# Residual layer: recurrent-convolution mixer, SwiGLU, gated per-layer embedding, final norm

A Trainium2 kernel in Tile, and a series of changes to it. Each change is traced through the code, then its result is given.

The kernel runs one layer in five phases: embedding product with normalisation, a streamed input projection with recurrence and convolution, the output projection, a streamed SwiGLU product, and the down projection with a gated embedding and a final norm. Each fp32 operand of a product is split into a high and a low F32R part, TensorE multiplies them in three matmuls, and in the input, output, SwiGLU and down projections seven block products replace eight in the Strassen-Winograd manner. Every product and transpose writes a bank of the single PSUM tag `ps`, which has 8 slots; ScalarE and VectorE empty the banks, and DMA moves weights and intermediates. Tile derives the semaphores from tile accesses and gives slots in the order of first writes within a tag. In the first two phases `in_turn` adds NoSync edges that fix the order of some TensorE groups.

## The inputs

The reference program's inputs, by name, type and shape:

~~~text
x: float32 [1, 1024, 1024]
p: float32 [1, 1, 1024, 256]
g_mix: float32 [1, 1024]
w_in: float32 [1, 1024, 7168]
conv4_w: float32 [1, 4, 1024]
conv4_b: float32 [1, 1024]
w_rg_r: float32 [1, 4, 256, 256]
b_rg_r: float32 [1, 4, 256]
w_rg_i: float32 [1, 4, 256, 256]
b_rg_i: float32 [1, 4, 256]
lru_lambda: float32 [1, 1024]
conv3_w: float32 [1, 3, 1024]
w_out: float32 [1, 1024, 1024]
g_ffn: float32 [1, 1024]
w_gate_up: float32 [1, 1024, 5632]
w_down: float32 [1, 2816, 1024]
g_ple: float32 [1, 1024]
w_ple_gate: float32 [1, 1024, 1024]
w_ple: float32 [1, 256, 1024]
g_final: float32 [1024]
~~~

## The kernel

This version passes the check below.

~~~python
from contextlib import ExitStack, nullcontext
import numpy as np
import concourse.bass as bass
import concourse.tile as tile
from concourse import mybir
from concourse.masks import make_identity
from concourse._compat import with_exitstack
F32 = mybir.dt.float32
F32R = mybir.dt.float32r
BF16 = mybir.dt.bfloat16
AF = mybir.ActivationFunctionType
ALU = mybir.AluOpType
P = 128
T = 1024
D = 1024
H = 512
DFF = 2816
NF = DFF // P
EPS = 1e-6
LEAD = 4
C_W4, C_B4, C_BR, C_BI, C_LAM, C_W3, C_GM, C_GF, C_GP, NCST = 0, 32, 40, 48, 56, 64, 88, 96, 104, 112
RX, RY, CB, CC, CX, GR, GC = range(7)
SECTION_ORDER = (RX, CC, CX, CB, GC, GR, RY)
PAIRS = [(h, s) for h in range(4) for s in SECTION_ORDER]
@with_exitstack
def kernel_body(ctx, tc, x, pT, w_in, w_gu, w_rg, w_out, w_down, w_pg, w_ple, cst, g_fin, out):
    nc = tc.nc
    def pool(st, name, bufs):
        return st.enter_context(tc.tile_pool(name=name, bufs=bufs, reuse_waits="tile"))
    cp = ctx.enter_context(tc.tile_pool(name="cp", bufs=1))
    ops = ctx.enter_context(tc.tile_pool(name="ops", bufs=7))
    sm = ctx.enter_context(tc.tile_pool(name="sm", bufs=2))
    ctx.enter_context(tc.tile_pool(name="line", bufs=1)).tile([P, 80], F32, name="line")
    pp = ctx.enter_context(tc.tile_pool(name="pp", bufs=8, space=bass.MemoryType.PSUM))
    m_d = tc.dram_tile([D, T], F32, name="m_d")
    act_d = tc.dram_tile([DFF, T], F32, name="act_d")
    x2_d = tc.dram_tile([T, D], F32, name="x2_d")
    x3_d = tc.dram_tile([T, D], F32, name="x3_d")
    pe_d = tc.dram_tile([T, D], F32, name="pe_d")
    def bank(name):
        return pp.tile([P, H], F32, tag="ps", name=name)
    def sooner(n):
        return tc.high_priority(offset=n) if n else nullcontext()
    ident = cp.tile([P, P], F32, name="ident")
    make_identity(nc, ident)
    cs = cp.tile([P, NCST], F32, name="cs")
    negc = cp.tile([P, 8], F32, name="negc")
    posc = cp.tile([P, 8], F32, name="posc")
    def col(c):
        return cs[:, c:c + 1]
    def split(hi, lo, src):
        nc.scalar.copy(hi, src)
        nc.vector.tensor_sub(lo, src, hi.bitcast(F32))
    def op_of(pieces, name):
        t = ops.tile([P, 2, 4, H], F32R, tag="op", name=name)
        k = 0
        for q in pieces:
            n = q.shape[1]
            split(t[:, 0, k:k + n], t[:, 1, k:k + n], q)
            k += n
        return t
    def each(fn, out, a, b):
        for o, i, j in zip(out, a, b):
            fn(o, i, j)
        return out
    add, sub = nc.vector.tensor_add, nc.vector.tensor_sub
    def halves(t, nk=4):
        return [t[:, 0:2], t[:, 2:nk]]
    def mm(ps, lhs, rhs, first, last, start):
        return [nc.tensor.matmul(ps, lhs(i), rhs(j), start=start and first and n == 0,
                                 stop=last and n == 2, skip_group_check=not start)
                for n, (i, j) in enumerate(((1, 0), (0, 1), (0, 0)))]
    def in_turn(groups):
        for a, b in zip(groups, groups[1:]):
            tc.add_manual_dep(b[0].ins, a[-1].ins.name,
                              mybir.DependencyInfo(mybir.DependencyClass.NoSync, mybir.DependencyReason.DATA),
                              reason="order of TensorE")
    def squares(ss, n, piece, jp):
        junk = jp.tile([P, D], BF16, tag="junk", name="junk", bufs=1)
        nc.scalar.activation(junk[:, :piece.shape[1]], piece, AF.Square, accum_out=ss[:, n:n + 1])
    root = [None]
    def rstd(ss, nb):
        v = sm.tile([P, nb], F32, name="rv")
        total = ss[:, 0:nb]
        for n in range(nb, ss.shape[1], nb):
            add(v, total, ss[:, n:n + nb])
            total = v
        nc.vector.tensor_scalar(out=v, in0=total, scalar1=1.0 / D, scalar2=EPS, op0=ALU.mult, op1=ALU.add)
        s = sm.tile([P, nb], F32, name="rs")
        root[0] = nc.scalar.sqrt(s, v)
        y = sm.tile([P, nb], F32, name="ry")
        nc.vector.reciprocal(y, s)
        t = sm.tile([P, nb], F32, name="rt")
        nc.vector.tensor_mul(t, y, y)
        nc.vector.scalar_tensor_tensor(out=t, in0=t, scalar=-0.5, in1=v, op0=ALU.mult, op1=ALU.mult)
        z = sm.tile([P, nb], F32, name="rz")
        nc.vector.scalar_tensor_tensor(out=z, in0=t, scalar=1.5, in1=y, op0=ALU.add, op1=ALU.mult)
        return z
    def scale_rows(xt, y, spread):
        for b in range(4):
            if spread:
                nc.vector.tensor_scalar_mul(xt[b], xt[b], y[:, b:b + 1])
            else:
                nc.scalar.activation(xt[b], xt[b], AF.Copy, scale=y[:, b:b + 1])
    turned = []
    def transposed(xt, kk):
        ps = bank("tp")
        turned.append([nc.tensor.transpose(ps[:, b * P:(b + 1) * P], xt[b][:, kk * P:(kk + 1) * P], ident)
                       for b in range(4)])
        return ps
    def norm_half(xt, ss, gc, piece, spread):
        scale_rows(xt, rstd(ss, 4), spread)
        quarters = []
        for kh in range(2):
            q = [piece(), piece()]
            for k in range(4):
                kk = 4 * kh + k
                ps = transposed(xt, kk)
                dst = q[k // 2][:, k % 2]
                if spread and k % 2:
                    nc.vector.tensor_scalar_mul(dst, ps, col(gc + kk))
                else:
                    nc.scalar.activation(dst, ps, AF.Copy, scale=col(gc + kk))
            quarters.append(q)
        return quarters
    def right_operands(r11, r21, xt, ss, gc, piece, held=0):
        o = [op_of(r11, "b11"), op_of(r21, "b21")]
        banks = [bank("X") for _ in range(held)]
        for t in banks:
            nc.vector.memset(t[:, 0:1], 0.0)
        scale_rows(xt, rstd(ss, 4), True)
        second = []
        for kh in range(2):
            q = [piece(), piece()]
            for k in range(4):
                kk = 4 * kh + k
                ps = transposed(xt, kk)
                t = r11[k // 2][:, k % 2]
                nc.vector.scalar_tensor_tensor(out=t, in0=ps, scalar=col(gc + kk), in1=t,
                                               op0=ALU.mult, op1=ALU.subtract)
                nc.scalar.activation(q[k // 2][:, k % 2], ps, AF.Copy, scale=col(gc + kk))
            second.append(q)
            o.append(op_of(r11, "t%d" % (kh + 1)))
        r12, r22 = second
        with tc.high_priority(offset=-160):
            t3 = op_of(each(sub, r12, r22, r12), "t3")
            o.append(op_of(r22, "b22"))
            o.append(t3)
            o.append(op_of(each(sub, r21, r21, r11), "t4"))
        return o, banks
    def stream_pools(st):
        return {n: pool(st, n, bufs) for n, bufs in (("w1", 4), ("w2", 4), ("ws", 2), ("wp", 5), ("ev", 4), ("e0", LEAD), ("wq", 2))}
    def stream(pools, srcs, hops, banks, take, pump=lambda: None, ahead=2, made=None, turns=None):
        n_pairs = len(srcs)
        order = (1, 2, 6, 5, 7, 3, 4)
        lead = min(LEAD, n_pairs)
        seq = [(q, i) for q in range(lead) for i in (1, 2)]
        slots = []
        for q in range(n_pairs):
            base = 5 * q if q < lead else 5 * (lead - 1) + 7 * (q - lead + 1)
            slots += [(base + 2 * n, q, i) for n, i in enumerate(order) if n > 1 or q >= lead]
        seq += [(q, i) for _, q, i in sorted(slots)]
        parts, dma = {}, [None]
        def part(q, i, j):
            if (q, i, j) not in parts:
                t = pools["w%d" % i].tile([P, 4, P], F32, tag="w", name="part")
                dma[0] = nc.sync.dma_start(out=t, in_=srcs[q][i - 1][:, 4 * (j - 1):4 * j])
                parts[q, i, j] = t
            return parts[q, i, j]
        def source(q, i):
            if i < 3:
                s = part(q, 1, i)
                if q < lead:
                    del parts[q, 1, i]
                return (s,)
            if i == 6:
                a11, a12, a21, a22 = (part(q, *ij) for ij in ((1, 1), (1, 2), (2, 1), (2, 2)))
                s1 = parts[q, 0, 0] = pools["ws"].tile([P, 4, P], F32, tag="ws", name="s1")
                add(s1, a21, a22)
                sub(a21, a11, a21)
                sub(a11, s1, a11)
                sub(a12, a12, a11)
            return (parts.pop((q, *{6: (1, 1), 5: (0, 0), 7: (2, 1), 3: (1, 2), 4: (2, 2)}[i])),)
        def high(s, k):
            t = pools["wq" if k >= 2 * lead and k % 7 > 4 else "wp"].tile([P, 2, 4, P], F32R, tag="wop", name="wop")
            nc.scalar.copy(t[:, 0], s)
            return t, s
        def low(t, s):
            sub(t[:, 1], s, t[:, 0].bitcast(F32))
            return t
        ready = [list(seq), [], [], []]
        def advance(n):
            for j, (fn, by) in reversed(list(enumerate(((source, 2), (high, 1), (low, 0))))):
                k = n + ahead + by
                if 0 <= k < len(seq):
                    with sooner(200 if k < 2 * lead else 0):
                        ready[j + 1].append(fn(*ready[j][k], *((k,) if j == 1 else ())))
        def keep(ps, name):
            t = pools["ev"].tile([P, H], F32, tag="ev", name=name)
            with tc.high_priority(offset=200):
                nc.scalar.copy(t, ps)
            return t
        right = dict(zip((1, 2, 5, 6, 3, 7, 4), hops))
        for n in range(-ahead - 2, 0):
            advance(n)
        X, Y, s1, p5, u2 = {}, {}, {}, {}, {}
        for n, (q, i) in enumerate(seq):
            advance(n)
            w = ready[3][n]
            if i == 1:
                ps = X[q] = banks.pop(0) if banks else bank("X")
            elif i == 2:
                ps = bank("Z")
            elif i == 5:
                ps = Y[q] = bank("Y")
            else:
                ps = (Y if i == 3 else X)[q]
            r = right[i]
            front = made is not None and n < 2 * lead
            with sooner(150 if front else 0):
                g = []
                for k in range(4):
                    g += mm(ps, lambda s: w[:, s, k, :], lambda s: r[:, s, k, :], k == 0, k == 3, i in (1, 2, 5))
            if front:
                made.append(g)
                if n == 2 * lead - 1:
                    in_turn(turns(made))
            if i == 1:
                s1[q] = keep(ps, "s1")
            elif i == 2:
                take(q)(0, 0, ps, s1.pop(q))
            elif i == 5:
                p5[q] = keep(ps, "p5")
            elif i == 6:
                u2[q] = keep(ps, "u2")
            elif i == 3:
                take(q)(0, 1, ps, u2.pop(q))
            elif i == 7:
                take(q)(1, 1, ps, p5.pop(q))
            else:
                take(q)(1, 0, ps, None)
            pump()
        return dma[0].ins
    def deferred(work=()):
        due, count = [], [0]
        def later(n, fn):
            if n:
                due.append((count[0] + n, fn))
            else:
                fn()
        def pump():
            count[0] += 1
            now = [fn for n, fn in due if n <= count[0]]
            due[:] = [(n, fn) for n, fn in due if n > count[0]]
            for fn in now:
                fn()
            if work and next(work[0], False) is False:
                work.pop(0)
        def flush():
            while due or work:
                pump()
        return later, pump, flush
    def outer(a, b, s1, nk, acc, after=lambda i: None, mid=lambda: None):
        def prep(i):
            if i == 1:
                return op_of(a[0, 0], "a11"), op_of(b[0, 0], "b11")
            if i == 2:
                return op_of(a[0, 1], "a12"), op_of(b[1, 0], "b21")
            if i == 5:
                each(add, s1, a[1, 0], a[1, 1])
                each(sub, b[0, 0], b[0, 1], b[0, 0])
                return op_of(s1, "s1"), op_of(b[0, 0], "t1")
            if i == 6:
                each(sub, a[1, 0], a[0, 0], a[1, 0])
                each(sub, a[0, 0], s1, a[0, 0])
                each(sub, b[0, 0], b[1, 1], b[0, 0])
                return op_of(a[0, 0], "s2"), op_of(b[0, 0], "t2")
            if i == 3:
                each(sub, a[0, 1], a[0, 1], a[0, 0])
                return op_of(a[0, 1], "s4"), op_of(b[1, 1], "b22")
            if i == 7:
                each(sub, b[0, 1], b[1, 1], b[0, 1])
                return op_of(a[1, 0], "s3"), op_of(b[0, 1], "t3")
            each(sub, b[1, 0], b[1, 0], b[0, 0])
            return op_of(a[1, 1], "a22"), op_of(b[1, 0], "t4")
        order = (1, 2, 5, 6, 3, 7, 4)
        gives = {1: (0, 0), 2: (0, 0), 5: (1, 1), 6: (0, 1), 3: (0, 1), 7: (1, 1), 4: (1, 0)}
        queue = [prep(1), prep(2)]
        X = [bank("X") for _ in range(4)]
        Y = None
        for n, i in enumerate(order):
            ao, bo = queue.pop(0)
            if 0 < n < 5:
                queue.append(prep(order[n + 2]))
            if i == 2:
                banks = [bank("Z") for _ in range(4)]
            elif i == 5:
                banks = Y = [bank("Y") for _ in range(4)]
            else:
                banks = Y if i == 3 else X
            for tb in range(4):
                for k in range(nk):
                    mm(banks[tb], lambda s: ao[:, s, k, tb * P:(tb + 1) * P], lambda s: bo[:, s, k, :],
                       k == 0, k == nk - 1, i in (1, 2, 5))
                with tc.high_priority(offset=250):
                    acc(gives[i][0] * 4 + tb, gives[i][1], banks[tb])
            after(i)
            if i == 1:
                mid()
                queue.append(prep(5))
    def load(pieces, src, r0, c0, eng=nc.sync):
        for q in pieces:
            n = q.shape[1]
            eng.dma_start(out=q, in_=src[r0:r0 + n * P, c0:c0 + H].rearrange("(k p) t -> p k t", p=P))
            r0 += n * P
    class Frame:
        def __init__(self, st, name, nq):
            self.pq = pool(st, name + "q", nq)
            self.pb = pool(st, name + "b", 4)
            self.pj = pool(st, name + "j", 1)
            self.pa = pool(st, name + "a", 4)
            self.pr = pool(st, name + "r", 4)
        def q(self, name, nk=4):
            return halves(self.pq.tile([P, 4, H], F32, tag="q", name=name), nk)
        def xs(self, name="xt"):
            return [(self.pa if b < 4 else self.pb).tile([P, D], F32, tag="x", name=name) for b in range(8)]
        def r(self):
            return self.pr.tile([P, 2, H], F32, tag="r", name="r")
        def r_late(self):
            return self.pa.tile([P, 2, H], F32, tag="x", name="r_late")
    def x_pieces():
        for half, dh in ((0, 0), (1, 1), (0, 1), (1, 0)):
            for b in range(4 * half, 4 * half + 4):
                yield b, dh
    def load_x(src, xt, part=None):
        for b, dh in x_pieces():
            nc.sync.dma_start(out=xt[b][:, dh * H:(dh + 1) * H], in_=src[b * P:(b + 1) * P, dh * H:(dh + 1) * H])
    def stats():
        return [sm.tile([P, 8], F32, name="ss") for _ in range(2)]
    def residual(xt, ss, fr, last, store):
        def acc(b, dh, ps):
            piece = xt[b][:, dh * H:(dh + 1) * H]
            add(piece, ps, piece)
        def after(i):
            if not last:
                return
            half, dh = {3: (0, 1), 7: (1, 1), 4: (1, 0)}.get(i, (None, None))
            if half is None:
                return
            if i == 3:
                for b in range(4):
                    squares(ss[0], b, xt[b][:, 0:H], fr.pj)
                    nc.sync.dma_start(out=store[b * P:(b + 1) * P, 0:H], in_=xt[b][:, 0:H])
            for b in range(4 * half, 4 * half + 4):
                piece = xt[b][:, dh * H:(dh + 1) * H]
                squares(ss[half], 4 * dh + b % 4, piece, fr.pj)
                nc.sync.dma_start(out=store[b * P:(b + 1) * P, dh * H:(dh + 1) * H], in_=piece)
        return acc, after
    with ExitStack() as st:
        fr = Frame(st, "p0", 5)
        warm = sm.tile([P, 1], F32, name="warm", bufs=1)
        nc.vector.memset(warm, 1.0)
        nc.scalar.sqrt(warm, warm)
        prow, wple = fr.q("prow"), fr.q("wple")
        pl, wl = (ops.tile([P, 2, 4, H], F32R, tag="op", name=n) for n in ("o_p", "o_wple"))
        for h in range(2):
            for k in range(2):
                for t, o, src in ((prow, pl, pT), (wple, wl, w_ple)):
                    nc.sync.dma_start(out=t[h][:, k], in_=src[k * P:(k + 1) * P, h * H:(h + 1) * H])
                    split(o[:, 0, 2 * h + k], o[:, 1, 2 * h + k], t[h][:, k])
        xt = fr.xs()
        xt = xt[4:] + xt[:4]
        for b in range(8):
            nc.sync.dma_start(out=xt[b], in_=x[b * P:(b + 1) * P, :])
            if b == 0:
                nc.sync.dma_start(out=cs, in_=cst)
        ss = stats()
        plg = []
        def ple(dh, tbs, wide=False):
            banks = {tb: bank("ple") for tb in tbs} if wide else {}
            steps = [(tb, k) for k in range(2) for tb in tbs] if wide else [(tb, k) for tb in tbs for k in range(2)]
            for tb, k in steps:
                ps = banks[tb] if wide else banks.setdefault(tb, bank("ple")) if k == 0 else banks[tb]
                c = (tb % 4) * P
                g = mm(ps, lambda s: pl[:, s, 2 * (tb // 4) + k, c:c + P], lambda s: wl[:, s, 2 * dh + k, :],
                       k == 0, k == 1, True)
                plg.append(g)
                if k == 0:
                    continue
                t = fr.pj.tile([P, H], F32, tag="peo", name="peo", bufs=2)
                (nc.vector.tensor_copy if dh == 0 and tb < 4 else nc.scalar.copy)(t, ps)
                nc.sync.dma_start(out=pe_d[tb * P:(tb + 1) * P, dh * H:(dh + 1) * H], in_=t)
        ple(0, range(4), True)
        ple(0, range(4, 8))
        ple(1, range(4))
        for b in range(4):
            squares(ss[0], b, xt[b], fr.pj)
        r11, r21 = norm_half(xt[0:4], ss[0][:, 0:4], C_GM, fr.r, True)
        ple(1, range(4, 8))
        for b in range(4):
            squares(ss[1], b, xt[4 + b], fr.pj)
        spare = []
        def r_late():
            if not spare:
                t = ops.tile([P, 2, 4, H], F32, tag="op", name="r_late")
                spare.extend(halves(t[:, 1]) + halves(t[:, 0]))
            return spare.pop()
        hops, banks = right_operands(r11, r21, xt[4:8], ss[1][:, 0:4], C_GM, r_late)
    with ExitStack() as st:
        sp = stream_pools(st)
        wp = sp["wp"]
        zp = pool(st, "zp", 7)
        tp = pool(st, "tp", 6)
        store = {}
        def ztile(name, early=False):
            return (sp["e0"].tile([P, 544], F32, tag="z", name=name)[:, 0:H + 4] if early
                    else zp.tile([P, H + 4], F32, tag="z", name=name))
        def ttile(name):
            return tp.tile([P, H], F32, tag="t", name=name)
        def gathered(dst, psum, sb):
            with tc.high_priority(offset=200):
                if sb is None:
                    nc.scalar.copy(dst, psum)
                else:
                    add(dst, psum, sb)
        def halo(sec, h, blk, width):
            a, b = store[sec, h, blk, 0], store[sec, h, blk, 1]
            nc.vector.memset(a[:, 4 - width:4], 0.0)
            nc.vector.tensor_copy(b[:, 4 - width:4], a[:, H + 4 - width:H + 4])
        def both(sec, h, blk):
            return (sec, h, blk, 0) in store and (sec, h, blk, 1) in store
        def recurrence(h):
            prev = [None, None]
            for half in range(2):
                xc, xo, rw, raw, gates, a = [], [], [], [], {}, []
                for blk in range(2):
                    c = 2 * h + blk
                    t = ttile("xc")
                    nc.scalar.activation(t, store[RX, h, blk, half][:, 4:H + 4], AF.Identity,
                                         scale=col(C_W4 + 24 + c), bias=col(C_B4 + c))
                    xc.append(t)
                for g in range(2):
                    t = sp["w2"].tile([P, 2, 256], F32, tag="w", name="rg_raw")
                    nc.sync.dma_start(out=t, in_=w_rg[h][:, g])
                    raw.append(t)
                def gate_high(g):
                    t = wp.tile([P, 2, 2, 256], F32R, tag="wop", name="rg_w")
                    nc.scalar.copy(t[:, 0], raw[g])
                    rw.append(t)
                def gate_low(g):
                    sub(rw[g][:, 1], raw[g], rw[g][:, 0].bitcast(F32))
                def gate_mm(g):
                    for blk in range(2):
                        ps = gates[blk, g] = bank("rg")
                        for it in range(2):
                            mm(ps, lambda s: rw[g][:, s, it, blk * P:(blk + 1) * P], lambda s: xo[it][:, s],
                               it == 0, it == 1, True)
                def gate_out(g):
                    for blk in range(2):
                        t = ttile("gate")
                        nc.scalar.activation(t, gates[blk, g], AF.Sigmoid, bias=col((C_BR, C_BI)[g] + 2 * h + blk))
                        gates[blk, g] = t
                yield
                for blk in range(2):
                    c = 2 * h + blk
                    xr, t = store.pop((RX, h, blk, half)), xc[blk]
                    for k in (2, 1, 0):
                        nc.vector.scalar_tensor_tensor(out=t, in0=xr[:, k + 1:k + 1 + H], scalar=col(C_W4 + 8 * k + c),
                                                       in1=t, op0=ALU.mult, op1=ALU.add)
                gate_high(0)
                yield
                for blk in range(2):
                    t = wp.tile([P, 2, H], F32R, tag="wop", name="xo")
                    nc.scalar.copy(t[:, 0], xc[blk])
                    xo.append(t)
                gate_low(0)
                yield
                for blk in range(2):
                    sub(xo[blk][:, 1], xc[blk], xo[blk][:, 0].bitcast(F32))
                gate_high(1)
                yield
                gate_mm(0)
                gate_low(1)
                yield
                gate_out(0)
                gate_mm(1)
                yield
                gate_out(1)
                for blk in range(2):
                    c = 2 * h + blk
                    r = gates[blk, 0]
                    t = ttile("a")
                    nc.scalar.activation(t, r, AF.Exp, scale=negc[:, c:c + 1])
                    nc.scalar.activation(r, r, AF.Tanh, scale=posc[:, c:c + 1])
                    a.append(t)
                yield
                squared = [bank("m2"), bank("m2")]
                for blk in range(2):
                    nc.vector.tensor_mul(xc[blk], xc[blk], gates[blk, 1])
                    nc.scalar.activation(squared[blk], a[blk], AF.Square)
                yield
                for blk in range(2):
                    r = gates[blk, 0]
                    nc.vector.scalar_tensor_tensor(out=r, in0=squared[blk], scalar=1.0, in1=r,
                                                   op0=ALU.add, op1=ALU.mult)
                yield
                for blk in range(2):
                    nc.scalar.sqrt(gates[blk, 0], gates[blk, 0])
                yield
                for blk in range(2):
                    nc.vector.tensor_mul(xc[blk], xc[blk], gates[blk, 0])
                    hs = ztile("hs", True)[:, 0:H]
                    nc.vector.tensor_tensor_scan(out=hs, data0=a[blk], data1=xc[blk],
                                                 initial=0.0 if half == 0 else prev[blk][:, H - 1:H],
                                                 op0=ALU.mult, op1=ALU.add)
                    prev[blk] = hs
                    store["h", h, blk, half] = hs
                yield
        def softplus():
            lam = cs[:, C_LAM:C_LAM + 8]
            def tiny(name):
                return sm.tile([P, 8], F32, name=name, bufs=1)
            neg, e, s, q, w = tiny("neg"), tiny("e"), tiny("s"), tiny("q"), tiny("w")
            nc.vector.tensor_scalar_mul(neg, lam, -1.0)
            nc.vector.tensor_tensor(out=w, in0=neg, in1=lam, op=ALU.max)
            with tc.issue_after(root[0].ins):
                nc.scalar.activation(e, w, AF.Exp, scale=-1.0)
            nc.vector.tensor_scalar_add(q, e, 2.0)
            nc.vector.reciprocal(q, q)
            nc.vector.tensor_mul(s, e, q)
            nc.vector.tensor_mul(q, s, s)
            nc.vector.memset(w, 1.0 / 19)
            for n in (17, 15, 13, 11, 9, 7, 5, 3, 1):
                nc.vector.tensor_mul(w, w, q)
                nc.vector.tensor_scalar_add(w, w, 1.0 / n)
            nc.vector.tensor_mul(w, w, s)
            nc.vector.tensor_scalar_mul(w, w, 2.0)
            nc.vector.tensor_scalar_max(neg, neg, 0.0)
            nc.vector.tensor_add(w, w, neg)
            nc.vector.tensor_scalar_mul(posc, w, 8.0)
            nc.vector.tensor_scalar_mul(negc, w, -8.0)
        work = []
        later, pump, flush = deferred(work)
        def need(key):
            while key not in store:
                next(work[0])
            return store[key]
        def gate_v(h, blk, half):
            key = h, blk, half
            if ("v", *key) not in store:
                return
            v = store["v", *key]
            for sec in (CB, GC):
                if (sec, *key) in store:
                    nc.vector.tensor_mul(v, v, store.pop((sec, *key)))
        def taker(h, sec):
            def take(blk, half, psum, sb):
                key = (h, blk, half)
                if sec in (RX, CC):
                    t = store[sec, *key] = ztile("z", h == 0 and blk == half == 0)
                    gathered(t[:, 4:H + 4], psum, sb)
                    if sec == RX and both(RX, h, blk):
                        halo(RX, h, blk, 3)
                        if both(RX, h, 1 - blk):
                            if h == 0:
                                softplus()
                            work.append(recurrence(h))
                    return
                t = ztile("z", h == 0 and sec in SECTION_ORDER[:LEAD])[:, 0:H]
                fn = {RY: AF.Gelu_apprx_tanh, GR: AF.Sigmoid, GC: AF.Sigmoid}.get(sec)
                if fn is not None and sb is None:
                    nc.scalar.activation(t, psum, fn)
                else:
                    gathered(t, psum, sb)
                    if fn is not None:
                        later(1, lambda: nc.scalar.activation(t, t, fn))
                later(2 if fn is not None else 1, lambda: use(t, *key))
            def use(t, *key):
                h, blk, half = key
                if sec == CX:
                    c = store.pop((CC, *key))
                    nc.vector.tensor_mul(c[:, 4:H + 4], c[:, 4:H + 4], t)
                    store[CX, *key] = c
                    if both(CX, h, blk):
                        halo(CX, h, blk, 2)
                        later(1, lambda: conv3(h, blk, 0))
                        later(2, lambda: conv3(h, blk, 1))
                elif sec in (CB, GC):
                    store[sec, *key] = t
                    gate_v(*key)
                elif sec == GR:
                    hs = need(("h", *key))
                    store["g", *key] = t
                    nc.vector.tensor_mul(t, t, hs)
                else:
                    v = store.pop(("v", *key))
                    nc.vector.tensor_mul(t, t, store.pop(("g", *key)))
                    add(v, v, t)
                    r0 = (2 * h + blk) * P
                    nc.sync.dma_start(out=m_d[r0:r0 + P, half * H:(half + 1) * H], in_=v)
            return take
        def conv3(h, blk, half):
            c = 2 * h + blk
            s = store.pop((CX, h, blk, half))
            v = ztile("v")[:, 0:H]
            nc.scalar.activation(v, s[:, 4:H + 4], AF.Copy, scale=col(C_W3 + 16 + c))
            def rest():
                for k in (1, 0):
                    nc.vector.scalar_tensor_tensor(out=v, in0=s[:, k + 2:k + 2 + H], scalar=col(C_W3 + 8 * k + c),
                                                   in1=v, op0=ALU.mult, op1=ALU.add)
                store["v", h, blk, half] = v
                gate_v(h, blk, half)
            later(1, rest)
        def turns(made):
            t, e = list(turned[:16]), list(plg)
            return (e[:24] + t[:8] + e[24:25])
        loaded = stream(sp, [w_in[s * 4 + h] for h, s in PAIRS], hops, banks, lambda n: taker(*PAIRS[n]), pump=pump, made=[], turns=turns)
        flush()
    def raw_pair(name):
        t = ops.tile([P, 2, 4, H], F32, tag="op", name=name)
        return t
    with ExitStack() as st:
        fr = Frame(st, "p2", 5)
        r1 = raw_pair("a11b11")
        a = {(0, 0): halves(r1[:, 0])}
        b = {(0, 0): halves(r1[:, 1])}
        with tc.issue_after(loaded):
            load(a[0, 0], m_d, 0, 0)
            load(b[0, 0], w_out, 0, 0)
        a[0, 1], b[1, 0] = fr.q("a12"), fr.q("b21")
        load(a[0, 1], m_d, H, 0)
        load(b[1, 0], w_out, H, 0, nc.gpsimd)
        xt = fr.xs()
        bc = raw_pair("bc")
        b[0, 1], b[1, 1] = halves(bc[:, 0]), halves(bc[:, 1])
        with tc.issue_after(loaded):
            load(b[0, 1], w_out, 0, H)
        a[1, 0], a[1, 1] = fr.q("a21"), fr.q("a22")
        load(a[1, 0], m_d, 0, H)
        load(a[1, 1], m_d, H, H)
        load_x(x, xt)
        load(b[1, 1], w_out, H, H)
        ss = stats()
        acc, after = residual(xt, ss, fr, True, x2_d)
        q_r = []
        def after2(i):
            after(i)
            if i == 3:
                q_r.extend(norm_half(xt[0:4], ss[0], C_GF, fr.r, False))
        outer(a, b, fr.q("s1"), 4, acc, after2)
        hops, banks = right_operands(*q_r, xt[4:8], ss[1], C_GF, fr.r_late, held=3)
    with ExitStack() as st:
        sp = stream_pools(st)
        ap = pool(st, "ap", 6)
        count = [0]
        held = {}
        later, pump, flush = deferred()
        def swiglu(f):
            def take(blk, half, psum, sb):
                t = psum
                if sb is not None:
                    count[0] += 1
                    t = (sp["e0"] if count[0] % 10 <= LEAD else ap).tile([P, H], F32, tag="a", name="a")
                    with tc.high_priority(offset=200):
                        add(t, psum, sb)
                if blk == 0:
                    nc.scalar.activation(t, t, AF.Silu)
                held[f, blk, half] = t
                if (f, 1 - blk, half) in held:
                    later(1 if sb is not None else 0, lambda: product(half))
            def product(half):
                r, u = held.pop((f, 0, half)), held.pop((f, 1, half))
                nc.vector.tensor_mul(r, u, r)
                nc.sync.dma_start(out=act_d[f * P:(f + 1) * P, half * H:(half + 1) * H], in_=r)
            return take
        loaded = stream(sp, [w_gu[f] for f in range(NF)], hops, banks, swiglu, pump)
        flush()
    with ExitStack() as st:
        fr = Frame(st, "p4", 5)
        chunks = ((0, 3), (6, 4), (14, 4))
        r1 = raw_pair("a11b11")
        qs = [fr.q(n) for n in ("a12", "b21", "a21", "a22", "s1")]
        bc = raw_pair("bc")
        xt = fr.xs()
        ss = stats()
        q_r = []
        for n, (f0, nk) in enumerate(chunks):
            k = [[q[0], q[1][:, 0:nk - 2]] for q in qs]
            a = {(0, 0): halves(r1[:, 0], nk), (0, 1): k[0], (1, 0): k[2], (1, 1): k[3]}
            b = {(0, 0): halves(r1[:, 1], nk), (1, 0): k[1], (0, 1): halves(bc[:, 0], nk), (1, 1): halves(bc[:, 1], nk)}
            r0, rh = f0 * P, nk * P
            with tc.issue_after(loaded):
                load(a[0, 0], act_d, r0, 0)
                load(b[0, 0], w_down, r0, 0)
            load(a[0, 1], act_d, r0 + rh, 0)
            load(b[1, 0], w_down, r0 + rh, 0, nc.gpsimd)
            with tc.issue_after(loaded):
                load(b[0, 1], w_down, r0, H)
            load(a[1, 0], act_d, r0, H, nc.gpsimd)
            load(a[1, 1], act_d, r0 + rh, H)
            if n == 0:
                load_x(x2_d, xt)
            load(b[1, 1], w_down, r0 + rh, H)
            acc, after = residual(xt, ss, fr, n == 2, x3_d)
            def after4(i):
                after(i)
                if n == 2 and i == 3:
                    q_r.extend(norm_half(xt[0:4], ss[0], C_GP, fr.r, False))
            outer(a, b, k[4], nk, acc, after4)
        raws = {(j, dh): fr.q("b") for dh in range(2) for j in range(2)}
        right = {}
        for dh in range(2):
            for j in range(2):
                load(raws[j, dh], w_pg, j * H, dh * H)
        def op_b(dh):
            for j in range(2):
                right[j, dh] = op_of(raws[j, dh], "b")
        def op_in_x(pieces, name):
            t = [[fr.pa.tile([P, 2, H], F32R, tag="x", name=name) for _ in range(2)] for _ in range(2)]
            for n, q in enumerate(pieces):
                split(t[0][n], t[1][n], q)
            return lambda s, k: t[s][k // 2][:, k % 2]
        def op_a(quarters):
            o = [op_of(quarters[0], "a")]
            return [lambda s, k: o[0][:, s, k], op_in_x(quarters[1], "a")]
        gf = fr.pj.tile([P, D], F32, tag="gf", name="gf")
        nc.sync.dma_start(out=gf, in_=g_fin)
        fin, fss = {}, {}
        def gate(b, dh, left, cuts=1, last=False):
            if b not in fin:
                t = fin[b] = fr.pq.tile([P, 2, D], F32, tag="q", name="fin")
                nc.sync.dma_start(out=t[:, 0], in_=x3_d[b * P:(b + 1) * P, :])
                nc.sync.dma_start(out=t[:, 1], in_=pe_d[b * P:(b + 1) * P, :])
                fss[b] = sm.tile([P, 3], F32, name="fss", bufs=4)
            c = (b % 4) * P
            width = H // cuts
            for cut in range(cuts):
                ps = bank("pg")[:, 0:width]
                r = slice(cut * width, (cut + 1) * width)
                for n, (i, j) in enumerate(((1, 0), (0, 1), (0, 0))):
                    for k in range(8):
                        nc.tensor.matmul(ps, left[k // 4](i, k % 4)[:, c:c + P], right[k // 4, dh][:, j, k % 4, r],
                                         start=n + k == 0, stop=n == 2 and k == 7)
                cols = slice(dh * H + cut * width, dh * H + (cut + 1) * width)
                xr, pr = fin[b][:, 0, cols], fin[b][:, 1, cols]
                t = nc.scalar.activation(ps, ps, AF.Sigmoid)
                if last and cut == cuts - 1:
                    with tc.issue_after(t.ins):
                        nc.scalar.sqrt(warm, warm)
                nc.vector.tensor_mul(pr, ps, pr)
                add(xr, xr, pr)
                squares(fss[b], dh + cut, xr, fr.pj)
                nc.vector.tensor_mul(xr, xr, gf[:, cols])
            if dh == 0:
                return
            y = rstd(fss[b][:, 0:1 + cuts], 1)
            for h in range(2):
                xr = fin[b][:, 0, h * H:(h + 1) * H]
                if h:
                    nc.scalar.activation(xr, xr, AF.Copy, scale=y)
                else:
                    nc.vector.tensor_scalar_mul(xr, xr, y)
                if last:
                    nc.sync.dma_start(out=out[b * P:(b + 1) * P, h * H:(h + 1) * H], in_=xr)
            if not last:
                nc.sync.dma_start(out=out[b * P:(b + 1) * P, :], in_=fin[b][:, 0])
        left0 = op_a(q_r)
        op_b(0)
        for b in range(2):
            gate(b, 0, left0)
        op_b(1)
        late = [p for n in ("r12", "r22") for p in fr.q(n)]
        q_late = norm_half(xt[4:8], ss[1], C_GP, lambda: late.pop(0), True)
        for b in range(2, 4):
            gate(b, 0, left0)
        left1 = [op_of(q_late[0], "a"), op_of(q_late[1], "a")]
        left1 = [lambda s, k, o=o: o[:, s, k] for o in left1]
        for b in range(4):
            gate(b, 1, left0)
        for b in range(4, 8):
            for dh in range(2):
                gate(b, dh, left1, 1 + (b == 7 and dh), b == 7 and dh)
def _columns(a):
    a = np.asarray(a).reshape(-1, 8, P)
    return a.transpose(2, 0, 1).reshape(P, -1)
def _pair_rows(w):
    n = w.shape[1]
    return np.ascontiguousarray(w.reshape(8, P, n, 2, P).transpose(2, 3, 1, 0, 4))
def _arrays(x, p, g_mix, w_in, conv4_w, conv4_b, w_rg_r, b_rg_r, w_rg_i, b_rg_i, lru_lambda, conv3_w, w_out,
            g_ffn, w_gate_up, w_down, g_ple, w_ple_gate, w_ple, g_final):
    c = np.ascontiguousarray
    n = lambda a: np.asarray(a)
    gu = n(w_gate_up)[0].reshape(D, 2, NF, P).transpose(0, 2, 1, 3)
    rg = np.stack([n(w_rg_r)[0], n(w_rg_i)[0]])
    return {
        "x": c(n(x)[0]),
        "pT": c(n(p)[0, 0].T),
        "w_in": _pair_rows(n(w_in)[0].reshape(D, 28, 2, P)),
        "w_gu": _pair_rows(gu),
        "w_rg": c(rg.reshape(2, 4, 2, P, 256).transpose(1, 3, 0, 2, 4)),
        "w_out": c(n(w_out)[0]),
        "w_down": c(n(w_down)[0]),
        "w_pg": c(n(w_ple_gate)[0]),
        "w_ple": c(n(w_ple)[0]),
        "cst": c(np.concatenate([_columns(n(a)[0]) for a in (conv4_w, conv4_b, b_rg_r, b_rg_i, lru_lambda, conv3_w,
                                                              g_mix, g_ffn, g_ple)], axis=1)),
        "g_fin": c(np.broadcast_to(n(g_final), (P, D))),
    }
def build(nc, arrays):
    args = [nc.dram_tensor(f"in_{k}", a.shape, mybir.dt.from_np(a.dtype), kind="ExternalInput").ap()
            for k, a in arrays.items()]
    out = nc.dram_tensor("out_0", (T, D), F32, kind="ExternalOutput").ap()
    with tile.TileContext(nc) as tc:
        kernel_body(tc, *args, out)
def kernel(**inputs):
    import concourse.bacc as bacc
    from concourse.bass_utils import run_bass_kernel_spmd as run
    arrays = _arrays(**inputs)
    nc = bacc.Bacc("TRN2", target_bir_lowering=False, num_devices=1, dynamic_dma_scratch_size=8192)
    build(nc, arrays)
    r = run(nc, [{f"in_{k}": a for k, a in arrays.items()}], core_ids=[0])
    return r.results[0]["out_0"].reshape(1, T, D)
~~~

## The check

Each version is built for the chip and then run in the instruction-level simulator with its race detector on. The run must end, and the outputs must be finite and agree with the reference within bounds. A version can fail by a data race (a PSUM bank conflict among them), a semaphore race, a deadlock, NaN or inf, wrong values, a read of memory that it has not written, or a refusal by the build. The simulator fills memory that was never written with NaN and refuses most reads of bytes that still belong to an earlier tile. Tile gives a tile its slot at its first write; tiles of one tag take their slots in the order in which the code first writes them, while other ready work may be reordered; a deadlock over slots is found when the kernel is built.

## Change 1, to the kernel above

~~~diff
--- before.py
+++ after.py
@@ -369,7 +369,6 @@
                     nc.sync.dma_start(out=t[h][:, k], in_=src[k * P:(k + 1) * P, h * H:(h + 1) * H])
                     split(o[:, 0, 2 * h + k], o[:, 1, 2 * h + k], t[h][:, k])
         xt = fr.xs()
-        xt = xt[4:] + xt[:4]
         for b in range(8):
             nc.sync.dma_start(out=xt[b], in_=x[b * P:(b + 1) * P, :])
             if b == 0:
@@ -399,13 +398,7 @@
         ple(1, range(4, 8))
         for b in range(4):
             squares(ss[1], b, xt[4 + b], fr.pj)
-        spare = []
-        def r_late():
-            if not spare:
-                t = ops.tile([P, 2, 4, H], F32, tag="op", name="r_late")
-                spare.extend(halves(t[:, 1]) + halves(t[:, 0]))
-            return spare.pop()
-        hops, banks = right_operands(r11, r21, xt[4:8], ss[1][:, 0:4], C_GM, r_late)
+        hops, banks = right_operands(r11, r21, xt[4:8], ss[1][:, 0:4], C_GM, fr.r_late)
     with ExitStack() as st:
         sp = stream_pools(st)
         wp = sp["wp"]
@@ -613,7 +606,8 @@
             later(1, rest)
         def turns(made):
             t, e = list(turned[:16]), list(plg)
-            return (e[:24] + t[:8] + e[24:25])
+            return (e[:22] + t[:4] + e[22:24] + t[4:8] + e[24:28] + made[:2] + t[8:12] + made[2:4] + t[12:16]
+                    + e[28:] + made[4:])
         loaded = stream(sp, [w_in[s * 4 + h] for h, s in PAIRS], hops, banks, lambda n: taker(*PAIRS[n]), pump=pump, made=[], turns=turns)
         flush()
     def raw_pair(name):
~~~

The change drops the rotation of `xt`, replaces the `ops`-backed `r_late` with `fr.r_late`, and gives `in_turn` a longer TensorE order that interleaves `plg`, `turned` and `made` groups. Two things are to be checked: whether each `fr.r_late` tile takes its `pa` slot only after the last read of the `xt` tile there, and whether the order in `turns` agrees with the code's first writes of `ps` banks.

`fr.xs()` draws blocks 0 to 3 from `pa`, tag `x`, 4 slots, and `fr.r_late` draws four more 4 KiB tiles of that tag. The last readers of `xt[0:4]` are the eight `transposed` calls in `norm_half`, `turned[0:8]`. None of them reads an `r_late` tile, and `right_operands` first writes those tiles after the release. This place holds.

`ple(1, range(4))` stands before `norm_half`, and `plg[22]` is the first write of its fourth bank, so in tag `ps` that bank precedes the bank of `turned[0]`. But `e[:22] + t[:4] + e[22:24]` makes `e[22]` wait for `t[3]`, hence for `t[2]`, `t[1]` and `t[0]`, while `t[0]` gets no bank before `e[22]` has written its own. The circle is closed. `made[:2] + t[8:12]` reverses banks too, but stands behind it.

Without `t[0]` there is no `r11`, no `b11` and no stream product. `high` fills the five `wp` slots for entries 0 to 4 of `seq`; entry 5 waits for a `wop` slot, parts pile up in `w1` and `w2`, and the build deadlocks.

Verdict: it deadlocks.

Result: the version deadlocked.

~~~text
DeadlockException: Deadlock detected!
Tile wop_597 (needed by I-598, InstTensorCopy from kernel.py::186) is waiting for a slot of tag 'wop' (without tag= or offset=, a tile's tag is its name) of pool 'wp' (bufs=5); all of that tag's slots are held by wop_542, wop_547, wop_552, wop_557, wop_577.
Tile part_641 (needed by I-642, InstDMACopy from kernel.py::167) is waiting for a slot of tag 'w' of pool 'w1' (bufs=4); all of that tag's slots are held by part_579, part_599, part_619, part_639.
Tile part_811 (needed by I-812, InstDMACopy from kernel.py::167) is waiting for a slot of tag 'w' of pool 'w2' (bufs=4); all of that tag's slots are held by part_643, part_645, part_711, part_713.
If the tiles on a line above must be live at the same time, raise bufs= for their tag or give some of them another tag.
  line 814, in kernel: build(nc, arrays)
[cut]
~~~

## Change 2, to the kernel above

~~~diff
--- before.py
+++ after.py
@@ -67,14 +67,9 @@
     def halves(t, nk=4):
         return [t[:, 0:2], t[:, 2:nk]]
     def mm(ps, lhs, rhs, first, last, start):
-        return [nc.tensor.matmul(ps, lhs(i), rhs(j), start=start and first and n == 0,
-                                 stop=last and n == 2, skip_group_check=not start)
-                for n, (i, j) in enumerate(((1, 0), (0, 1), (0, 0)))]
-    def in_turn(groups):
-        for a, b in zip(groups, groups[1:]):
-            tc.add_manual_dep(b[0].ins, a[-1].ins.name,
-                              mybir.DependencyInfo(mybir.DependencyClass.NoSync, mybir.DependencyReason.DATA),
-                              reason="order of TensorE")
+        for n, (i, j) in enumerate(((1, 0), (0, 1), (0, 0))):
+            nc.tensor.matmul(ps, lhs(i), rhs(j), start=start and first and n == 0,
+                             stop=last and n == 2, skip_group_check=not start)
     def squares(ss, n, piece, jp):
         junk = jp.tile([P, D], BF16, tag="junk", name="junk", bufs=1)
         nc.scalar.activation(junk[:, :piece.shape[1]], piece, AF.Square, accum_out=ss[:, n:n + 1])
@@ -102,11 +97,10 @@
                 nc.vector.tensor_scalar_mul(xt[b], xt[b], y[:, b:b + 1])
             else:
                 nc.scalar.activation(xt[b], xt[b], AF.Copy, scale=y[:, b:b + 1])
-    turned = []
     def transposed(xt, kk):
         ps = bank("tp")
-        turned.append([nc.tensor.transpose(ps[:, b * P:(b + 1) * P], xt[b][:, kk * P:(kk + 1) * P], ident)
-                       for b in range(4)])
+        for b in range(4):
+            nc.tensor.transpose(ps[:, b * P:(b + 1) * P], xt[b][:, kk * P:(kk + 1) * P], ident)
         return ps
     def norm_half(xt, ss, gc, piece, spread):
         scale_rows(xt, rstd(ss, 4), spread)
@@ -150,7 +144,7 @@
         return o, banks
     def stream_pools(st):
         return {n: pool(st, n, bufs) for n, bufs in (("w1", 4), ("w2", 4), ("ws", 2), ("wp", 5), ("ev", 4), ("e0", LEAD), ("wq", 2))}
-    def stream(pools, srcs, hops, banks, take, pump=lambda: None, ahead=2, made=None, turns=None):
+    def stream(pools, srcs, hops, banks, take, pump=lambda: None, ahead=2, early=0):
         n_pairs = len(srcs)
         order = (1, 2, 6, 5, 7, 3, 4)
         lead = min(LEAD, n_pairs)
@@ -216,15 +210,9 @@
             else:
                 ps = (Y if i == 3 else X)[q]
             r = right[i]
-            front = made is not None and n < 2 * lead
-            with sooner(150 if front else 0):
-                g = []
+            with sooner(150 if n < early else 0):
                 for k in range(4):
-                    g += mm(ps, lambda s: w[:, s, k, :], lambda s: r[:, s, k, :], k == 0, k == 3, i in (1, 2, 5))
-            if front:
-                made.append(g)
-                if n == 2 * lead - 1:
-                    in_turn(turns(made))
+                    mm(ps, lambda s: w[:, s, k, :], lambda s: r[:, s, k, :], k == 0, k == 3, i in (1, 2, 5))
             if i == 1:
                 s1[q] = keep(ps, "s1")
             elif i == 2:
@@ -369,29 +357,22 @@
                     nc.sync.dma_start(out=t[h][:, k], in_=src[k * P:(k + 1) * P, h * H:(h + 1) * H])
                     split(o[:, 0, 2 * h + k], o[:, 1, 2 * h + k], t[h][:, k])
         xt = fr.xs()
-        xt = xt[4:] + xt[:4]
         for b in range(8):
             nc.sync.dma_start(out=xt[b], in_=x[b * P:(b + 1) * P, :])
             if b == 0:
                 nc.sync.dma_start(out=cs, in_=cst)
         ss = stats()
-        plg = []
-        def ple(dh, tbs, wide=False):
-            banks = {tb: bank("ple") for tb in tbs} if wide else {}
-            steps = [(tb, k) for k in range(2) for tb in tbs] if wide else [(tb, k) for tb in tbs for k in range(2)]
-            for tb, k in steps:
-                ps = banks[tb] if wide else banks.setdefault(tb, bank("ple")) if k == 0 else banks[tb]
+        def ple(dh, tbs=range(8)):
+            for tb in tbs:
+                ps = bank("ple")
                 c = (tb % 4) * P
-                g = mm(ps, lambda s: pl[:, s, 2 * (tb // 4) + k, c:c + P], lambda s: wl[:, s, 2 * dh + k, :],
+                for k in range(2):
+                    mm(ps, lambda s: pl[:, s, 2 * (tb // 4) + k, c:c + P], lambda s: wl[:, s, 2 * dh + k, :],
                        k == 0, k == 1, True)
-                plg.append(g)
-                if k == 0:
-                    continue
                 t = fr.pj.tile([P, H], F32, tag="peo", name="peo", bufs=2)
                 (nc.vector.tensor_copy if dh == 0 and tb < 4 else nc.scalar.copy)(t, ps)
                 nc.sync.dma_start(out=pe_d[tb * P:(tb + 1) * P, dh * H:(dh + 1) * H], in_=t)
-        ple(0, range(4), True)
-        ple(0, range(4, 8))
+        ple(0)
         ple(1, range(4))
         for b in range(4):
             squares(ss[0], b, xt[b], fr.pj)
@@ -399,13 +380,7 @@
         ple(1, range(4, 8))
         for b in range(4):
             squares(ss[1], b, xt[4 + b], fr.pj)
-        spare = []
-        def r_late():
-            if not spare:
-                t = ops.tile([P, 2, 4, H], F32, tag="op", name="r_late")
-                spare.extend(halves(t[:, 1]) + halves(t[:, 0]))
-            return spare.pop()
-        hops, banks = right_operands(r11, r21, xt[4:8], ss[1][:, 0:4], C_GM, r_late)
+        hops, banks = right_operands(r11, r21, xt[4:8], ss[1][:, 0:4], C_GM, fr.r_late)
     with ExitStack() as st:
         sp = stream_pools(st)
         wp = sp["wp"]
@@ -611,10 +586,7 @@
                 store["v", h, blk, half] = v
                 gate_v(h, blk, half)
             later(1, rest)
-        def turns(made):
-            t, e = list(turned[:16]), list(plg)
-            return (e[:24] + t[:8] + e[24:25])
-        loaded = stream(sp, [w_in[s * 4 + h] for h, s in PAIRS], hops, banks, lambda n: taker(*PAIRS[n]), pump=pump, made=[], turns=turns)
+        loaded = stream(sp, [w_in[s * 4 + h] for h, s in PAIRS], hops, banks, lambda n: taker(*PAIRS[n]), pump=pump, early=1)
         flush()
     def raw_pair(name):
         t = ops.tile([P, 2, 4, H], F32, tag="op", name=name)
~~~

The change removes `in_turn`, `turns` and the recorded matmul handles, makes `ple` finish one bank at a time, undoes the `xt` rotation, uses `fr.r_late`, and raises only the first stream product through `early=1`. Two things are to be checked: whether `ps` banks can be taken in code order without `in_turn`, and whether `fr.r_late` reuses `pa` slots only after `xt[0:4]` is last read.

Banks of tag `ps` are first written in code order: 8 by `ple(0)`, 4 by `ple(1, range(4))`, 8 by `norm_half`, 4 by `ple(1, range(4, 8))`, 8 by `right_operands`, then the stream's. Each of these 32 is emptied inside the first phase, by a copy into `peo` or by the writes that follow `transposed`, so each later bank waits only on earlier work. The removed edges were NoSync and carried no data. `sooner(150 if n < early else 0)` raises the priority of one product, whose bank still follows the 32. The order is free of circles.

`pa` has 4 slots, held by `xt[0:4]` until the eight transposes of `norm_half` have read them. The four `r_late` tiles, also 4 KiB, are first written from banks of `xt[4:8]`, which those transposes never need.

In `ops`, `pl`, `wl`, `b11`, `b21`, `t1`, `t2` and `t3` fill 7 slots; `b22` and `t4` take those of `pl` and `wl` after the last `ple` matmul. So `r_late` is read and released within the first phase, and stream tiles laid there wait on nothing of their own.

Verdict: it passes the check.

Result: the version passed the check.

## Change 3, to the kernel above

~~~diff
--- before.py
+++ after.py
@@ -369,7 +369,6 @@
                     nc.sync.dma_start(out=t[h][:, k], in_=src[k * P:(k + 1) * P, h * H:(h + 1) * H])
                     split(o[:, 0, 2 * h + k], o[:, 1, 2 * h + k], t[h][:, k])
         xt = fr.xs()
-        xt = xt[4:] + xt[:4]
         for b in range(8):
             nc.sync.dma_start(out=xt[b], in_=x[b * P:(b + 1) * P, :])
             if b == 0:
~~~

The change deletes the line that rotates `xt`, so in the first phase `xt[0:4]` come from pool `pa` and `xt[4:8]` from `pb`. Two things are to be checked: whether each row block of `x` still reaches the `ss` columns and transposes meant for it, and whether tiles of `stream_pools` laid over `pa` and `pb` can wait for the last reads there without a cycle.

`nc.sync.dma_start(out=xt[b], in_=x[b * P:(b + 1) * P, :])` fills list entry `b` from row block `b`. `squares(ss[0], b, xt[b], fr.pj)` and `squares(ss[1], b, xt[4 + b], fr.pj)` go by the same list, and so do `norm_half` on `xt[0:4]` with `ss[0]` and `right_operands` on `xt[4:8]` with `ss[1]`. Only the pool behind each entry differs, so every row block meets its own column of `ss` and its own transposes.

Blocks 0 to 3, now in `pa`, are last read by `turned[0:8]`; blocks 4 to 7, in `pb`, by `turned[8:16]`. A stream tile laid over either waits for those reads. All 16 transposes precede the first `bank("X")` of the stream in tag `ps`.

A cycle would need the first phase to wait on the stream. The edges of `e[:24] + t[:8] + e[24:25]` join only `plg` and `turned` groups, in their code order. In `ops`, `pl`, `wl`, `b11`, `b21`, `r_late`, `t1` and `t2` fill 7 slots; `t3`, `b22` and `t4` need three more, freed by `pl`, `wl` and `r_late` within the phase. Every wait points backwards.

Verdict: it passes the check.

Result: the version passed the check.

## Change 4, to the kernel above

~~~diff
--- before.py
+++ after.py
@@ -613,7 +613,7 @@
             later(1, rest)
         def turns(made):
             t, e = list(turned[:16]), list(plg)
-            return (e[:24] + t[:8] + e[24:25])
+            return (t[:8] + made[:1] + t[12:16])
         loaded = stream(sp, [w_in[s * 4 + h] for h, s in PAIRS], hops, banks, lambda n: taker(*PAIRS[n]), pump=pump, made=[], turns=turns)
         flush()
     def raw_pair(name):
~~~

The change replaces the order returned by `turns` with the first eight `turned` groups, then `made[0]`, then `turned[12:16]`, and leaves the `plg` groups out of it. Two things are to be checked: whether the weights and right operand of `made[0]` can be ready without waiting on `turned[12:16]`, and whether the forced order agrees with the code's first writes of tag `ps`.

`made[0]` reads the `wop` tile of entry 0 and `hops[0]`. The first comes from a DMA into `w1` through `high` and `low`. The second is `op_of(r11, "b11")`, and `r11` is written from the banks of `turned[0:4]`. None of these steps reads a bank of `turned[12:16]`, so the operands can be ready.

`turned[12:16]` are the `kh` = 1 transposes of `right_operands`, which is called before `stream`. In tag `ps` their four banks are therefore first written before the `bank("X")` of `made[0]`. But `t[:8] + made[:1] + t[12:16]` makes `t[12]` wait for the last matmul of `made[0]`. `made[0]` cannot take its bank until `t[12]` to `t[15]` have written theirs, and `t[12]` waits for `made[0]`: the circle is closed.

Later stream banks come after that `X`, so no product reads a `wop` tile. Entries 0 to 4 keep all five `wp` slots, and `wq` serves only indices from 8 up. The copy in `high` for entry 5 waits, its part and those behind it fill the four slots of `w1` and of `w2`, and the build deadlocks.

Verdict: it deadlocks.

Result: the version deadlocked.

~~~text
DeadlockException: Deadlock detected!
Tile wop_594 (needed by I-595, InstTensorCopy from kernel.py::186) is waiting for a slot of tag 'wop' (without tag= or offset=, a tile's tag is its name) of pool 'wp' (bufs=5); all of that tag's slots are held by wop_539, wop_544, wop_549, wop_554, wop_574.
Tile part_638 (needed by I-639, InstDMACopy from kernel.py::167) is waiting for a slot of tag 'w' of pool 'w1' (bufs=4); all of that tag's slots are held by part_576, part_596, part_616, part_636.
Tile part_808 (needed by I-809, InstDMACopy from kernel.py::167) is waiting for a slot of tag 'w' of pool 'w2' (bufs=4); all of that tag's slots are held by part_640, part_642, part_708, part_710.
If the tiles on a line above must be live at the same time, raise bufs= for their tag or give some of them another tag.
  line 820, in kernel: build(nc, arrays)
[cut]
~~~
